# A change to a kernel

A Trainium2 kernel in raw Bass. Each change is traced through the code before it is run; then its result is given, and at the end why.

## The inputs

From the reference program:

~~~python
D_MODEL = 1024
BATCH = 1
SEQ = 256
DEPTH = 1
CHUNK = 64
Q_BLOCK = 128
MIX_WIDTH = D_MODEL
CONV_CH = MIX_WIDTH // 2
CONV_K = 31
N_HEADS = 8
V_HEAD_DIM = (MIX_WIDTH - CONV_CH) // N_HEADS
QK_NOPE_DIM = 64
QK_ROPE_DIM = 32
QK_HEAD_DIM = QK_NOPE_DIM + QK_ROPE_DIM
Q_LORA_RANK = D_MODEL // 4
KV_LORA_RANK = D_MODEL // 8
ROPE_THETA = 10000.0
IN_WIDTH = 2 * CONV_CH + Q_LORA_RANK + KV_LORA_RANK + QK_ROPE_DIM
N_GROUPS = 4
EXPERTS_PER_GROUP = 8
N_EXPERTS = N_GROUPS * EXPERTS_PER_GROUP
TOP_K = 2
D_EXPERT = D_MODEL // 4
EPS = 1e-6
DEPTH_2 = 2
N_MIXERS = 2
N_LRU_LAYERS = (DEPTH_2 + 1) // 2
N_POOL_LAYERS = DEPTH_2 // 2
D_FF = 11 * D_MODEL // 4
D_RNN = 5 * D_MODEL // 4
LRU_HEADS = 16
LRU_HEAD_DIM = D_RNN // LRU_HEADS
CONV_WIDTH = 4
LRU_C = 8.0
POOL_WINDOWS = (2, 4, 8, 16)
POOL_GROUPS = len(POOL_WINDOWS)
POOL_GROUP_DIM = D_MODEL // POOL_GROUPS
PLE_DIM = 256
RMS_EPS = 1e-6
_drawn_inputs = setup_inputs
def setup_inputs(seed=0):
    out = dict(first_inputs(seed))
    for name, value in second_inputs(seed + 1).items():
        if name != "x":
            out[name + "_2"] = value
    return out
def setup_inputs(seed=0):
    import zlib
    import numpy as np
    out = dict(_drawn_inputs(seed))
    spreads = {}
    factors = {'b_ada': 4.516,
     'norm_mix': 8.0,
     'conv_b': 8.0,
     'conv_ln_g': 8.0,
     'conv_ln_b': 8.0,
     'q_a_norm': 8.0,
     'kv_a_norm': 8.0,
     'q_norm': 8.0,
     'k_norm': 8.0,
     'norm_ffn': 7.681,
     'b_group': 8.0,
     'b_expert': 8.0,
     'lru_conv_b_2': 171.584,
     'lru_b_a_2': 200.0,
     'lru_b_x_2': 200.0,
     'pool_b_2': 61.557,
     'ple_norm_2': 175.296,
     'ffn1_norm_2': 8.0,
     'mix_norm_2': 5.638,
     'lru_w_a_2': 46.48,
     'lru_w_x_2': 25.64,
     'lru_a_param_2': 41.112,
     'pool_scale_2': 6.896,
     'ffn2_norm_2': 8.0,
     'lru_w_in_2': 8.0,
     'lru_conv_w_2': 8.0,
     'lru_w_out_2': 8.0,
     'ple_w_gate_2': 2.951}
    for name, (base, spread) in spreads.items():
        noise = np.random.default_rng([zlib.crc32(name.encode()), seed]).standard_normal(out[name].shape)
        drawn = base * np.exp(spread * noise) if base else spread * noise
        out[name] = __import__('jax').numpy.asarray(drawn.astype(out[name].dtype))
    for name, factor in factors.items():
        out[name] = (out[name] * factor).astype(out[name].dtype)
    return out
~~~

## The kernel

This version passes the check below. Parts that the changes do not touch are left out, as marked.

~~~python
from contextlib import ExitStack
import concourse.bass as bass
from concourse import mybir
F32 = mybir.dt.float32
F32R = mybir.dt.float32r
I32 = mybir.dt.int32
ALU = mybir.AluOpType
ACT = mybir.ActivationFunctionType
AX = mybir.AxisListType.X
P = 128
T = 256
TT = T // P
D = 1024
KD = D // P
# ... lines 15 to 27 left out
EXPERTS = GROUPS * PER_GROUP
# ... lines 29 to 34 left out
KR = D_RNN // P
# ... lines 36 to 50 left out
N_PAIRS = EXPERTS // 2 + 4
PER_SET = 4
SETS = N_PAIRS // PER_SET
# ... lines 54 to 65 left out
VEC_B = [("ffn1_norm_2", 16), ("mix_norm_2", 16), ("ffn2_norm_2", 16), ("ple_norm_2", 16),
# ... lines 67 to 73 left out
        self.sem, self.n, self.counts, self.known = sem, 0, {}, False
    def up(self, key=None, by=1):
        self.n += by
        self.counts[key] = self.n
        return by
    def at(self, key):
        return self.counts[key] if self.known else self.counts.get(key, 1)
# ... lines 81 to 87 left out
def weight_stream():
# ... lines 89 to 93 left out
    def units(stage, names, n, index):
        gate, up, down = names
# ... lines 96 to 98 left out
        blocks = [(down, index, k * P, m * P, 1) for m in range(KD) for k in range(n)]
        for j in range(N_DOWN):
            entries.append(((stage, "down", j), blocks[j * PER_LOAD:(j + 1) * PER_LOAD],
# ... lines 102 to 130 left out
def build(nc, a, consts, out):
    ctx = ExitStack()
    with ctx:
# ... lines 134 to 148 left out
        first_unit = E["ffn1_0", "unit", 0]
# ... lines 150 to 156 left out
        xT = sb("xT", [P, KD, T])
        with nc.sbuf_tensor("one_hot", [P, 2, TT, SET], F32R) as one_hot:
            pass
        normed = sb("normed", [P, KR, T])
# ... lines 161 to 166 left out
        with nc.sbuf_tensor("dense_squares", [P, KD, T], F32) as dense_squares:
            pass
        h_hi = sb("h_hi", [P, 2, 2 * T], F32R)
# ... lines 170 to 223 left out
        head, attn, mix, moe = (Stage(signal, n) for n in ("head", "attn", "mix", "moe"))
# ... lines 225 to 229 left out
        ffn = {k: Stage(signal, k) for k in ("ffn1_0", "ffn2_0", "ffn1_1", "ffn2_1")}
# ... lines 231 to 238 left out
        cosT, sinT = normed[:, KD, :], normed[:, KD + 1, :]
# ... lines 240 to 252 left out
        q_sq = normed[:, 0:HEADS, :]
# ... lines 254 to 272 left out
        block_hi, block_lo = (h[:, :, :].rearrange("p a n -> p (a n)") for h in (h_hi, h_lo))
# ... lines 274 to 282 left out
        slot_gate = scratch(N_PAIRS)
# ... lines 284 to 316 left out
        def load_experts(L):
            for e in range(EXPERTS):
                p, b = e // 2, e % 4
                for part in range(3):
# ... lines 321 to 324 left out
                    if p >= 2 and part == 2:
                        L.wait_ge(moe.pe.sem, moe.pe.at(("down", p - 2)))
# ... lines 327 to 329 left out
        def sync_program(L):
            L.dma_start(x_tok, a["x"].rearrange("(t p) d -> p t d", p=P)).then_inc(
                x_in.sem, x_in.up("x", 16))
            for i, (_, _, k, width, _) in enumerate(entries):
                j = i - N_RAW
                if i == E["ffn1_0", "unit", 0]:
                    load_experts(L)
                    L.wait_ge(moe.pe.sem, moe.pe.at(("down", N_PAIRS - 2)))
                if i == E["ffn1_0", "unit", 2]:
                    L.wait_ge(moe.pe.sem, moe.pe.at(("down", N_PAIRS - 1)))
# ... lines 340 to 353 left out
        def tensor_program(T_):
# ... lines 355 to 452 left out
                    last.then_inc(head.pe.sem, head.pe.up(("xT", k // 2)))
            T_.wait_ge(head.act.sem, head.act.at("c"))
            T_.wait_ge(head.dve.sem, head.dve.at(("xT", 0)))
# ... lines 456 to 465 left out
                T_.wait_ge(head.dve.sem, head.dve.at(("xT", g)))
# ... lines 467 to 650 left out
            for t in range(TT):
                dst = bank[1][:, t * 64:t * 64 + NR]
                for k in range(KD):
                    T_.matmul(dst, normed[:, k, t * P:(t + 1) * P], w_route[:, k, :],
# ... lines 655 to 657 left out
            for n in range(4):
# ... lines 659 to 661 left out
                for k in range(4):
                    last = T_.transpose(bank[2 + n][:, k * P:(k + 1) * P],
                                        normed[:, 4 * half + k, t * P:(t + 1) * P], ident)
# ... lines 665 to 728 left out
            def down(p):
# ... lines 730 to 744 left out
                last.then_inc(moe.pe.sem, moe.pe.up(("down", p)))
            def combine(p):
                T_.wait_ge(moe.dve.sem, moe.dve.at(("slot_gate", p)))
                T_.wait_ge(moe.dve.sem, moe.dve.at(("block_lo", p)))
                final = p == N_PAIRS - 1
# ... lines 750 to 771 left out
            for p in range(N_PAIRS):
# ... lines 773 to 783 left out
                down(p)
            combine(N_PAIRS - 1)
            def feed_forward(name, turn=None):
                st = ffn[name]
# ... lines 788 to 814 left out
                for m in range(KD):
                    if m >= 2:
                        T_.wait_ge(st.dve.sem, st.dve.at(("xT", m - 2)))
                    for k in range(N_FF):
                        j, n = divmod(m * N_FF + k, PER_LOAD)
                        i = E[name, "down", j]
# ... lines 821 to 829 left out
                    if m < KD - 1:
                        last.then_inc(st.pe.sem, st.pe.up(("down", m)))
# ... lines 832 to 841 left out
            def embedding(layer):
                st, name, before = ple[layer], f"ple_{layer}", ffn[f"ffn2_{layer}"]
                T_.wait_ge(before.dve.sem, before.dve.at(("p_lo", 1)))
                T_.wait_ge(before.dve.sem, before.dve.at(("xT", KD - 1)))
# ... lines 846 to 856 left out
            feed_forward("ffn1_0")
# ... lines 858 to 904 left out
            feed_forward("ffn2_0", lambda: turn_p(0, ffn["ffn2_0"]))
# ... lines 906 to 941 left out
            feed_forward("ffn2_1", lambda: turn_p(1, ffn["ffn2_1"]))
# ... lines 943 to 948 left out
            for t in range(TT):
                for half in range(2):
                    b = 1 + 2 * t + half
                    for k in range(4):
                        last = T_.transpose(bank[b][:, k * P:(k + 1) * P],
                                            normed[:, 4 * half + k, t * P:(t + 1) * P], ident)
                    last.then_inc(st.pe.sem, st.pe.up(("y", t, half)))
        def scalar_program(S):
# ... lines 957 to 976 left out
            def square(st, src, k, n=KD, key="x"):
                S.activation(squares_of(st)[:, k, :], src[:, k, :], ACT.Square).then_inc(
                    st.act.sem, st.act.up((key, "sq", k)))
            def hi(st, key, k, src):
                S.activation(a_hi[:, k, :], src, ACT.Copy).then_inc(st.act.sem,
                                                                    st.act.up((key, k)))
# ... lines 983 to 997 left out
            for k in range(KD):
                if k % 2 == 0:
                    S.wait_ge(head.dve.sem, head.dve.at(("xT", k // 2)))
                square(head, xT, k)
# ... lines 1002 to 1011 left out
            for k in range(KD):
                S.wait_ge(head.dve.sem, head.dve.at(("h", k)))
                hi(head, "h_hi", k, normed[:, k, :])
# ... lines 1015 to 1095 left out
            for j in range(HEADS // 2):
                S.wait_ge(attn.dve.sem, attn.dve.at(("y", j)))
                hi(attn, "y_hi", KC + j, normed[:, KC + j, :])
# ... lines 1099 to 1101 left out
            for c in range(KC):
# ... lines 1103 to 1105 left out
                square(mix, conv, c, KC, "conv")
            root(mix, "conv")
            for c in range(KC):
# ... lines 1109 to 1114 left out
                hi(mix, "y_hi", c, conv[:, c, :])
            ahead(("out", 2))
            ahead(("out", 3))
            for k in range(KD):
                S.wait_ge(mix.dve.sem, mix.dve.at(("xT", k)))
                if k == 0:
                    S.wait_ge(mix.pe.sem, mix.pe.at(("conv", "sum")))
                square(mix, xT, k)
# ... lines 1123 to 1140 left out
            for p in range(N_PAIRS):
# ... lines 1142 to 1145 left out
                    moe.act.sem, moe.act.up(("silu", p)))
                S.wait_ge(moe.pe.sem, moe.pe.at(("hidden_t", p)))
                if p >= 2:
                    S.wait_ge(moe.pe.sem, moe.pe.at(("down", p - 2)))
                S.activation(hidden_t[p % 2], pair(0)[:, 0, :].rearrange("p (k n) -> p k n", k=2),
                             ACT.Copy).then_inc(moe.act.sem, moe.act.up(("hidden_t", p)))
                if p == N_PAIRS - 1:
                    splits(E["ffn1_0", "unit", 1])
                g, k = p // PER_SET + 1, 2 * (p % PER_SET)
                if g < SETS:
                    copy_chosen(g, k, 0)
                S.wait_ge(moe.pe.sem, moe.pe.at(("down", p)))
                S.wait_ge(moe.dve.sem, moe.dve.at(("slot_gate", p)))
                if p:
                    S.wait_ge(moe.pe.sem, moe.pe.at(("combined", p - 1)))
                for half in range(2):
                    S.activation(block_hi[:, half * 512:(half + 1) * 512], bank[2 + half][:, :],
                                 ACT.Copy, scale=slot_gate[:, p:p + 1]).then_inc(
                        moe.act.sem, moe.act.up(("block_hi", p, half)))
            def scaled_split(st, k, free):
                square(st, xT, k)
                S.wait_ge(st.dve.sem, st.dve.at(("h", k)))
                if k == 0:
                    free()
                hi(st, "h_hi", k, normed[:, k, :])
            def scaled_splits(st, wait_x, free):
                for k in range(KD):
                    wait_x(k)
                    scaled_split(st, k, free)
            def feed_forward(name, then, turn=None):
                st = ffn[name]
                ahead((name, "unit", 0))
                root(st, "x")
                for u in range(N_FF):
                    h, b = hid[:, u % 2, :].rearrange("p (c t) -> p c t", c=2), 2 * (u % 3)
                    S.wait_ge(w_used.sem, w_used.at(E[name, "unit", u]))
                    if u >= 2:
                        S.wait_ge(st.dve.sem, st.dve.at(("hid_lo", u - 2)))
                    S.activation(h, psum[:, b:b + 2, T:2 * T], ACT.Copy).then_inc(
                        st.act.sem, st.act.up(("copied", u)))
                    if u < N_FF - 2:
                        splits(E[name, "unit", u] + 1 + AHEAD)
                    S.wait_ge(st.dve.sem, st.dve.at(("scaled", u)))
                    S.activation(h[:, 0, :], h[:, 0, :], ACT.Silu).then_inc(
                        st.act.sem, st.act.up(("silu", u)))
                    S.wait_ge(st.dve.sem, st.dve.at(("hid", u)))
                    S.activation(h_all[:, u, 0:T], h[:, 0, :], ACT.Copy).then_inc(
                        st.act.sem, st.act.up(("hid_hi", u)))
                for m in range(KD):
                    if m == 0:
                        splits(E[name, "down", 0] + AHEAD)
                    if m < KD - 1:
                        S.wait_ge(st.pe.sem, st.pe.at(("down", m)))
                    else:
                        S.wait_ge(w_used.sem, w_used.at(E[name, "down", N_DOWN - 1]))
                    if m < 2:
                        S.wait_ge(st.dve.sem, st.dve.at(("hid_lo", N_FF - 2 + m)))
                    else:
                        S.wait_ge(st.dve.sem, st.dve.at(("xT", m - 2)))
                    S.activation(hid[:, m % 2, 0:T], bank[6 + m % 2][:, T:2 * T], ACT.Copy,
                                 scale=0.5).then_inc(st.act.sem, st.act.up(("half", m)))
                    S.wait_ge(st.dve.sem, st.dve.at(("xT", m)))
                    then(m)
                    splits(E[name, "down", 0] + (m + 1) * N_FF // PER_LOAD + AHEAD)
                    if m == 4 and turn:
                        turn()
            def turn_p(st):
                for k in range(2):
                    S.wait_ge(st.dve.sem, st.dve.at("pT"))
                    hi(st, "p_hi", KD + k, pT[:, k, :])
            def embedding(layer):
                st, name = ple[layer], f"ple_{layer}"
                ahead((name, "gate", 0))
                ahead((name, "gate", 2))
                root(st, "x")
                for j in range(4):
                    if j == 3:
                        ahead((name, "gate", 3))
                    g = sg[:, 2 * j:2 * j + 2, :]
                    S.wait_ge(st.dve.sem, st.dve.at(("gate", j)))
# ... lines 1226 to 1233 stand in the diff
            S.wait_ge(lru.dve.sem, lru.dve.at("abs"))
            S.activation(lru_e, lru_e, ACT.Exp, scale=-1.0).then_inc(lru.act.sem,
                                                                     lru.act.up("exp"))
            def gelu_pair(j):
                g = lru_gelu[:, 2 * j:2 * j + 2, :]
                w = hid[:, j % 2, :].rearrange("p (c t) -> p c t", c=2)
                S.wait_ge(lru.dve.sem, lru.dve.at(("evac", 5 + j)))
                if j >= 2:
                    S.wait_ge(lru.dve.sem, lru.dve.at(("gelu", j - 2)))
                S.activation(w, g, ACT.Square).then_inc(lru.act.sem, lru.act.up(("g_sq", j)))
                S.wait_ge(lru.act.sem, lru.act.at(("g_sq", j)))
                S.activation(w, w, ACT.Copy, scale=0.044715, bias=1.0).then_inc(
                    lru.act.sem, lru.act.up(("g_poly", j)))
                S.wait_ge(lru.dve.sem, lru.dve.at(("g_cube", j)))
                S.activation(w, w, ACT.Tanh, scale=0.7978845608028654).then_inc(
                    lru.act.sem, lru.act.up(("tanh", j)))
            def scan_gates(half):
                for c in range(half * HALF, (half + 1) * HALF):
                    bk = pair(gate_bank[c])
                    S.wait_ge(lru.pe.sem,
                              lru.pe.at(("gates", min(c + 1, (half + 1) * HALF - 1))))
                    S.activation(normed[:, c, :], bk[:, 0, :], ACT.Sigmoid,
                                 bias=col("lru_b_a_2", c)).then_inc(lru.act.sem,
                                                                    lru.act.up(("r", c)))
                    S.activation(i_of[:, c, :], bk[:, 1, :], ACT.Sigmoid,
                                 bias=col("lru_b_x_2", c)).then_inc(lru.act.sem,
                                                                    lru.act.up(("ig", c)))
            def scan_half(half):
                chunks = range(half * HALF, (half + 1) * HALF)
                rt = normed[:, half * HALF:(half + 1) * HALF, :]
                S.wait_ge(lru.act.sem, lru.act.at(("ig", KR - 1)))
                for c in chunks:
                    S.activation(a_of[:, c, :], normed[:, c, :], ACT.Exp,
                                 scale=log_rate[:, c:c + 1])
                    S.activation(i_of[:, c, :], normed[:, c, :], ACT.Tanh,
                                 scale=lru_z[:, c:c + 1]).then_inc(lru.act.sem,
                                                                   lru.act.up(("th", c)))
                    S.wait_ge(lru.act.sem, lru.act.at(("th", c)))
                    S.activation(normed[:, c, :], a_of[:, c, :], ACT.Square).then_inc(
                        lru.act.sem, lru.act.up(("a_sq", c)))
                S.wait_ge(lru.dve.sem, lru.dve.at(("mult", chunks[-1])))
                S.activation(rt, rt, ACT.Sqrt).then_inc(lru.act.sem, lru.act.up(("root", half)))
                for c in chunks:
                    S.wait_ge(lru.dve.sem, lru.dve.at(("y", c)))
                    if c == 0:
                        S.wait_ge(w_used.sem, w_used.at(E["lru_in", 9]))
                    hi(lru, "y_hi", c, lru_gelu[:, c, :])
            ahead(("lru_in", 0))
            ahead(("lru_in", 2))
            root(lru, "x")
            ahead(("lru_in", 3))
            ahead(("lru_in", 4))
            ahead(("lru_in", 5))
            gelu_pair(0)
            ahead(("lru_in", 6))
            scan_gates(0)
            gelu_pair(1)
            ahead(("lru_in", 7))
            gelu_pair(2)
            ahead(("lru_in", 8))
            scan_gates(1)
            gelu_pair(3)
            ahead(("lru_in", 9))
            gelu_pair(4)
            scan_half(0)
            scan_half(1)
            for j in range(KR // 2):
                ahead(("lru_out", j))
            scaled_splits(ffn["ffn2_0"], lambda k: S.wait_ge(lru.dve.sem, lru.dve.at(("xT", k))),
                          lambda: S.wait_ge(w_used.sem, w_used.at(E["lru_out", KR // 2 - 1])))
            feed_forward("ffn2_0", lambda m: scaled_split(ple[0], m, last_unit("ffn2_0")),
                         lambda: turn_p(ffn["ffn2_0"]))
            embedding(0)
            scaled_splits(ffn["ffn1_1"],
                          lambda k: S.wait_ge(ple[0].dve.sem, ple[0].dve.at(("xT", k // 2))),
                          lambda: S.wait_ge(w_used.sem, w_used.at(E["ple_0", "gate", 3])))
            feed_forward("ffn1_1", lambda m: scaled_split(pool_mix, m, last_unit("ffn1_1")))
            root(pool_mix, "x")
            ahead("pool_w")
            S.wait_ge(pool_mix.dve.sem, pool_mix.dve.at(("x", "roots")))
# ... lines 1314 to 1322 left out
            scaled_splits(ffn["ffn2_1"],
                          lambda k: S.wait_ge(pool_mix.dve.sem, pool_mix.dve.at(("xT", k))),
                          lambda: S.wait_ge(w_used.sem, w_used.at(E["pool_w"])))
            feed_forward("ffn2_1", lambda m: scaled_split(ple[1], m, last_unit("ffn2_1")),
                         lambda: turn_p(ffn["ffn2_1"]))
            embedding(1)
            for k in range(KD):
                S.wait_ge(ple[1].dve.sem, ple[1].dve.at(("xT", k // 2)))
                square(tail, xT, k)
# ... lines 1332 to 1338 left out
        def vector_program(V):
# ... lines 1340 to 1408 left out
                V.wait_ge(head.pe.sem, head.pe.at(("xT", j)))
                V.tensor_copy(xT[:, 2 * j:2 * j + 2, :], pair(1 + j)).then_inc(
                    d.sem, d.up(("xT", j)))
# ... lines 1412 to 1414 left out
            for k in range(0, KD, 2):
                V.tensor_tensor(normed[:, k:k + 2, :], xT[:, k:k + 2, :], rstd2,
                                ALU.mult).then_inc(d.sem, d.up(("normed", k)))
# ... lines 1418 to 1445 left out
            for k in range(KD + 1):
                if k < KD:
                    V.tensor_scalar(normed[:, k, :], normed[:, k, :], gmod[:, 0, k:k + 1],
                                    mod[:, k:k + 1], ALU.mult, ALU.add).then_inc(
                        d.sem, d.up(("h", k)))
                if k:
                    lo(head, "h_lo", k - 1, normed[:, k - 1, :], "h_hi")
# ... lines 1453 to 1507 left out
            for j in range(HEADS // 2):
# ... lines 1509 to 1523 left out
                V.tensor_tensor(q_sq[0:QK, 2 * j:2 * j + 2, :], pair(b2)[0:QK],
                                normed[0:QK, KD + 1:KD + 2, :].to_broadcast([QK, 2, T]),
# ... lines 1526 to 1560 left out
            for j in range(HEADS // 2):
                V.wait_ge(attn.pe.sem, attn.pe.at(("y", j)))
                V.tensor_copy(normed[:, KC + j, :], pair(1 + j)[:, 0, :]).then_inc(
                    d.sem, d.up(("y", j)))
                lo(attn, "y_lo", KC + j, normed[:, KC + j, :], "y_hi")
# ... lines 1566 to 1596 left out
                                           ALU.mult, ALU.add).then_inc(d.sem, d.up(("xT", m)))
# ... lines 1598 to 1601 left out
            for k in range(KD):
                V.scalar_tensor_tensor(normed[:, k, :], xT[:, k, :], gmod[:, 1, k:k + 1], rstd,
                                       ALU.mult, ALU.mult).then_inc(d.sem, d.up(("scaled2", k)))
            for k in range(KD):
                V.wait_ge(d.sem, d.at(("scaled2", k)))
                V.tensor_scalar(normed[:, k, :], normed[:, k, :],
# ... lines 1608 to 1693 left out
                step(V.tensor_scalar(index_f, index_f, float(P), row_no, ALU.mult, ALU.add))
                step(V.tensor_copy(index_i[:, :], index_f), "index")
                step(V.tensor_scalar(first_e, first_e, float(SLOTS), -float(SLOTS), ALU.mult,
                                     ALU.add))
                for t in range(TT):
                    V.tensor_tensor(pr[:, t, :], rank[:, t, :], first_e, ALU.add).then_inc(
                        d.sem, d.up())
                step(V.tensor_scalar(scr, rank, MARK + SLOTS, None, ALU.is_ge))
                step(V.tensor_tensor(pr, pr, scr, ALU.mult))
                for hot, spot_ in ((hot1, spot1), (hot2, spot2)):
                    step(V.tensor_tensor(hot, hot, pr, ALU.mult))
                    step(V.tensor_reduce(spot_, hot, AX, ALU.add))
            def spread_others(g):
                gated, hot = gated_hot[g % 2], one_hot[:, g % 2]
                V.wait_ge(moe.pe.sem, moe.pe.at(("hot_t", PER_SET * (g - 1) - 1)))
                for t in range(TT):
                    step(V.tensor_scalar(gated[:, t, :], slot_no, spot1[:, t, :], gate1[:, t, :],
                                         ALU.is_equal, ALU.mult))
                    step(V.tensor_scalar(spare[:, 0:2, :].rearrange("p a n -> p a n"), slot_no.rearrange(
                        "p (a n) -> p a n", a=2), spot2[:, t, :], gate2[:, t, :], ALU.is_equal,
                        ALU.mult))
                    step(V.tensor_tensor(gated[:, t, :].rearrange("p (a n) -> p a n", a=2),
                                         gated[:, t, :].rearrange("p (a n) -> p a n", a=2), spare,
                                         ALU.add), ("gated", g))
                V.wait_ge(moe.pe.sem, moe.pe.at(("chosen", g - 2, KD - 1)))
                V.tensor_scalar(hot, gated, 0.0, None, ALU.is_gt).then_inc(d.sem, d.up(("hot", g)))
            def copy_chosen(g, k, b):
                V.wait_ge(moe.pe.sem, moe.pe.at(("chosen", g, k)))
                if k == 1 and g >= 2:
                    V.wait_ge(moe.pe.sem, moe.pe.at(("gate_up", PER_SET * (g - 1) - 1)))
                V.tensor_copy(chosen[g % 2][:, k, :], bank[b][:, :]).then_inc(
                    d.sem, d.up(("chosen", g, k)))
            for n in range(4):
                V.wait_ge(moe.act.sem, moe.act.at(("h2_hi", n)))
                at = slice(n % 2 * 512, (n % 2 + 1) * 512)
                V.tensor_tensor(h2_lo[:, n // 2, at], bank[2 + n][:, :],
                                h2_hi[:, n // 2, at].bitcast(F32), ALU.subtract).then_inc(
                    d.sem, d.up(("h2_lo", n)))
            spread_set(0)
            place_others()
            for k in range(1, KD, 2):
                copy_chosen(0, k, k % 4)
            spread_set(1)
            for p in range(N_PAIRS):
                V.wait_ge(moe.pe.sem, moe.pe.at(("hot_t", p)))
                if p >= 2:
                    V.wait_ge(moe.pe.sem, moe.pe.at(("combined", p - 2)))
                V.tensor_scalar(turned_hot[p % 2], pair(1)[:, 0, :], 0.0, None, ALU.is_gt).then_inc(
                    d.sem, d.up())
                V.tensor_reduce(slot_gate[:, p:p + 1], pair(1)[:, 0, :], AX, ALU.max).then_inc(
                    d.sem, d.up(("slot_gate", p)))
                V.wait_ge(moe.act.sem, moe.act.at(("silu", p)))
                V.tensor_tensor(hidden[p % 2], hidden[p % 2], bank[0][:, 2 * P:4 * P],
                                ALU.mult).then_inc(d.sem, d.up(("hidden", p)))
                if p == N_PAIRS - 1:
                    splits(E["ffn1_0", "unit", 1])
                g, k = p // PER_SET + 1, 2 * (p % PER_SET)
                if g < SETS:
                    copy_chosen(g, k + 1, 1)
                V.wait_ge(d.sem, d.n)
                for half in range(2):
                    V.wait_ge(moe.act.sem, moe.act.at(("block_hi", p, half)))
                    if p and half == 0:
                        V.wait_ge(moe.pe.sem, moe.pe.at(("combined", p - 1)))
                    at = slice(half * 512, (half + 1) * 512)
                    V.scalar_tensor_tensor(block_lo[:, at], bank[2 + half][:, :],
                                           slot_gate[:, p:p + 1], block_hi[:, at].bitcast(F32),
                                           ALU.mult, ALU.subtract).then_inc(
                        d.sem, d.up(("block_lo", p)))
                if p % PER_SET == PER_SET - 1 and g + 1 < SETS:
                    if g + 1 < LAST_SET:
                        spread_set(g + 1)
                    else:
                        spread_others(g + 1)
            def add_banks(st, key, factor):
                for m in range(KD):
                    if m < 6:
                        V.wait_ge(st.pe.sem, st.pe.at((key, m // 2)))
                    else:
                        V.wait_ge(w_used.sem, w_used.at(E[key]))
# ... lines 1774 to 1784 stand in the diff
                if k:
                    lo(st, "h_lo", k - 1, normed[:, k - 1, :], "h_hi")
                if k == KD - 1:
                    lo(st, "h_lo", k, normed[:, k, :], "h_hi")
            def scaled_splits(st, wait_x, gain):
                for k in range(KD):
                    wait_x(k)
                    scaled_split(st, k, gain)
            def gain_of(name, layer):
                return lambda k: col(name, layer * KD + k)
            def feed_forward(name, then, turn=None):
                st, d = ffn[name], ffn[name].dve
                def add(u):
                    h, b = hid[:, u % 2, :].rearrange("p (c t) -> p c t", c=2), 2 * (u % 3)
                    V.wait_ge(st.act.sem, st.act.at(("copied", u)))
                    V.tensor_tensor(h, psum[:, b:b + 2, 0:T], h, ALU.add).then_inc(
                        d.sem, d.up(("added", u)))
                def hidden_lo(u):
                    V.wait_ge(st.act.sem, st.act.at(("hid_hi", u)))
                    V.tensor_tensor(h_all[:, u, T:2 * T], hid[:, u % 2, 0:T],
                                    h_all[:, u, 0:T].bitcast(F32), ALU.subtract).then_inc(
                        d.sem, d.up(("hid_lo", u)))
                ahead((name, "unit", 0))
                sum_squares_start(st, "x", KD, 6)
                add(0)
                sum_squares_end(st, "x", 7)
                for u in range(N_FF):
                    h = hid[:, u % 2, :].rearrange("p (c t) -> p c t", c=2)
                    if u:
                        hidden_lo(u - 1)
                        add(u)
                    V.wait_ge(d.sem, d.n)
                    V.tensor_tensor(h, h, rstd2, ALU.mult).then_inc(d.sem, d.up(("scaled", u)))
                    if u < N_FF - 2:
                        splits(E[name, "unit", u] + 1 + AHEAD)
                    V.wait_ge(st.act.sem, st.act.at(("silu", u)))
                    V.wait_ge(d.sem, d.n)
                    V.tensor_tensor(h[:, 0, :], h[:, 0, :], h[:, 1, :], ALU.mult).then_inc(
                        d.sem, d.up(("hid", u)))
                hidden_lo(N_FF - 1)
                for m in range(KD):
                    if m == 0:
                        splits(E[name, "down", 0] + AHEAD)
                    V.wait_ge(st.act.sem, st.act.at(("half", m)))
                    V.scalar_tensor_tensor(xT[:, m, :], bank[6 + m % 2][:, 0:T], 0.5, xT[:, m, :],
                                           ALU.mult, ALU.add).then_inc(d.sem, d.up())
                    V.wait_ge(d.sem, d.n)
                    V.tensor_tensor(xT[:, m, :], xT[:, m, :], hid[:, m % 2, 0:T],
                                    ALU.add).then_inc(d.sem, d.up(("xT", m)))
                    V.wait_ge(d.sem, d.n)
                    then(m)
                    splits(E[name, "down", 0] + (m + 1) * N_FF // PER_LOAD + AHEAD)
                    if m == 4 and turn:
                        turn()
            def turn_p(st):
                V.wait_ge(st.pe.sem, st.pe.at("pT"))
                V.tensor_copy(pT, pair(2)).then_inc(st.dve.sem, st.dve.up("pT"))
                for k in range(2):
                    lo(st, "p_lo", KD + k, pT[:, k, :], "p_hi")
                st.dve.counts["p_lo", 1] = st.dve.n
            def embedding(layer):
                st, name, before = ple[layer], f"ple_{layer}", ffn[f"ffn2_{layer}"]
                d = st.dve
                ahead((name, "gate", 0))
                sum_squares_start(st, "x", KD, 3)
                ahead((name, "gate", 2))
                sum_squares_end(st, "x", 3)
                def start(j):
                    V.wait_ge(w_used.sem, w_used.at(E[name, "gate", max(j, 1)]))
                    V.wait_ge(d.sem, d.n)
                    V.tensor_tensor(sg[:, 2 * j:2 * j + 2, :], pair(j), rstd2,
                                    ALU.mult).then_inc(d.sem, d.up(("gate", j)))
                def end(j):
                    g, x2 = sg[:, 2 * j:2 * j + 2, :], xT[:, 2 * j:2 * j + 2, :]
                    V.wait_ge(st.act.sem, st.act.at(("gate", j)))
                    if j < 3:
                        V.wait_ge(st.pe.sem, st.pe.at(((name, "proj"), j)))
                    else:
                        V.wait_ge(w_used.sem, w_used.at(E[name, "proj"]))
                    V.tensor_tensor(g, g, pair(4 + j), ALU.mult).then_inc(d.sem,
                                                                          d.up(("proj", j)))
                    V.wait_ge(d.sem, d.n)
                    V.tensor_tensor(x2, x2, g, ALU.add).then_inc(d.sem, d.up(("xT", j)))
                for j in range(4):
                    if j == 3:
                        ahead((name, "gate", 3))
                    start(j)
# ... lines 1872 to 1879 stand in the diff
            def chain(ins, key=None):
                ins.then_inc(lru.dve.sem, lru.dve.up(key))
                V.wait_ge(lru.dve.sem, lru.dve.n)
            chain(V.tensor_scalar(lru_v, param, -1.0, None, ALU.mult))
            chain(V.tensor_tensor(lru_e, lru_v, param, ALU.max), "abs")
            V.wait_ge(lru.act.sem, lru.act.at("exp"))
            chain(V.tensor_scalar(lru_z, lru_e, 2.0, None, ALU.add))
            chain(V.reciprocal(lru_z, lru_z))
            chain(V.tensor_tensor(lru_z, lru_z, lru_e, ALU.mult))
            chain(V.tensor_tensor(lru_z2, lru_z, lru_z, ALU.mult))
            chain(V.tensor_scalar(log_rate, lru_z2, 1.0 / 17, 1.0 / 15, ALU.mult, ALU.add))
            for n in (13, 11, 9, 7, 5, 3, 1):
                chain(V.tensor_tensor(log_rate, log_rate, lru_z2, ALU.mult))
                chain(V.tensor_scalar(log_rate, log_rate, 1.0 / n, None, ALU.add))
            chain(V.tensor_tensor(log_rate, log_rate, lru_z, ALU.mult))
            chain(V.tensor_scalar(lru_v, lru_v, 0.0, None, ALU.max))
            chain(V.scalar_tensor_tensor(log_rate, log_rate, 2.0, lru_v, ALU.mult, ALU.add))
            chain(V.tensor_scalar(lru_z, log_rate, LRU_C, None, ALU.mult))
            chain(V.tensor_scalar(log_rate, log_rate, -LRU_C, None, ALU.mult), "rates")
            def evacuate(n, b, dst, key):
                V.wait_ge(w_used.sem, w_used.at(E["lru_in", key]))
                V.tensor_tensor(dst, pair(b), rstd2, ALU.mult).then_inc(d.sem, d.up(("evac", n)))
            def convolve(c):
                V.wait_ge(d.sem, d.n)
                V.tensor_scalar(lru_xc[:, c, :], normed[:, c, :], col("lru_conv_w_2", 3 * KR + c),
                                col("lru_conv_b_2", c), ALU.mult, ALU.add).then_inc(
                    d.sem, d.up(("conv", c)))
                for k in range(3):
                    shift = 3 - k
                    V.wait_ge(d.sem, d.n)
                    V.scalar_tensor_tensor(
                        lru_xc[:, c, shift:], normed[:, c, 0:T - shift],
                        col("lru_conv_w_2", k * KR + c), lru_xc[:, c, shift:],
                        ALU.mult, ALU.add).then_inc(d.sem, d.up(("conv", c)))
            def gelu_cube(j):
                w = hid[:, j % 2, :].rearrange("p (c t) -> p c t", c=2)
                V.wait_ge(lru.act.sem, lru.act.at(("g_poly", j)))
                V.tensor_tensor(w, w, lru_gelu[:, 2 * j:2 * j + 2, :], ALU.mult).then_inc(
                    d.sem, d.up(("g_cube", j)))
            def gelu_end(j):
                g = lru_gelu[:, 2 * j:2 * j + 2, :]
                w = hid[:, j % 2, :].rearrange("p (c t) -> p c t", c=2)
                V.wait_ge(lru.act.sem, lru.act.at(("tanh", j)))
                V.scalar_tensor_tensor(g, w, 1.0, g, ALU.add, ALU.mult).then_inc(
                    d.sem, d.up(("gelu", j)))
            def scan_gates(half):
                for c in range(half * HALF, (half + 1) * HALF):
                    V.wait_ge(lru.act.sem, lru.act.at(("ig", c)))
                    V.tensor_tensor(lru_xc[:, c, :], lru_xc[:, c, :], i_of[:, c, :],
                                    ALU.mult).then_inc(d.sem, d.up(("gated", c)))
            def scan_half(half):
                chunks = range(half * HALF, (half + 1) * HALF)
                for c in chunks:
                    V.wait_ge(lru.act.sem, lru.act.at(("a_sq", c)))
                    V.scalar_tensor_tensor(normed[:, c, :], normed[:, c, :], 1.0, i_of[:, c, :],
                                           ALU.add, ALU.mult).then_inc(d.sem, d.up(("mult", c)))
                V.wait_ge(lru.act.sem, lru.act.at(("root", half)))
                for c in chunks:
                    V.tensor_tensor(lru_xc[:, c, :], lru_xc[:, c, :], normed[:, c, :],
                                    ALU.mult).then_inc(d.sem, d.up())
                    V.wait_ge(d.sem, d.n)
                    V.tensor_tensor_scan(normed[:, c, :], a_of[:, c, :], lru_xc[:, c, :],
                                         0.0, ALU.mult, ALU.add).then_inc(d.sem, d.up())
                    V.wait_ge(d.sem, d.n)
                    V.scalar_tensor_tensor(lru_gelu[:, c, :], lru_gelu[:, c, :], 0.5,
                                           normed[:, c, :], ALU.mult, ALU.mult).then_inc(
                        d.sem, d.up(("y", c)))
                    if c > chunks[0]:
                        lo(lru, "y_lo", c - 1, lru_gelu[:, c - 1, :], "y_hi")
                lo(lru, "y_lo", c, lru_gelu[:, c, :], "y_hi")
            ahead(("lru_in", 0))
            sum_squares_start(lru, "x", KD, 3)
            ahead(("lru_in", 2))
            sum_squares_end(lru, "x", 3)
            V.wait_ge(d.sem, d.n)
            evacuate(0, 0, normed[:, 0:2, :], 1)
            evacuate(1, 1, normed[:, 2:4, :], 1)
            convolve(0)
            convolve(1)
            evacuate(2, 2, normed[:, 4:6, :], 2)
# ... lines 1960 to 1962 left out
            evacuate(3, 3, normed[:, 6:8, :], 3)
            ahead(("lru_in", 4))
            convolve(4)
            evacuate(4, 0, normed[:, 8:10, :], 4)
# ... lines 1967 to 1998 left out
            scaled_splits(ffn["ffn2_0"], lambda k: V.wait_ge(lru.dve.sem, lru.dve.at(("xT", k))),
                          gain_of("ffn2_norm_2", 0))
            feed_forward("ffn2_0", lambda m: scaled_split(ple[0], m, gain_of("ple_norm_2", 0)),
                         lambda: turn_p(ffn["ffn2_0"]))
            embedding(0)
            scaled_splits(ffn["ffn1_1"],
                          lambda k: V.wait_ge(ple[0].dve.sem, ple[0].dve.at(("xT", k // 2))),
                          gain_of("ffn1_norm_2", 1))
            feed_forward("ffn1_1", lambda m: scaled_split(pool_mix, m, gain_of("mix_norm_2", 1)))
# ... lines 2008 to 2024 left out
                    d.sem, d.up(("xT", k)))
                V.wait_ge(d.sem, d.n)
            scaled_splits(ffn["ffn2_1"],
                          pooled, gain_of("ffn2_norm_2", 1))
            feed_forward("ffn2_1", lambda m: scaled_split(ple[1], m, gain_of("ple_norm_2", 1)),
                         lambda: turn_p(ffn["ffn2_1"]))
# ... lines 2031 to 2034 left out
            for k in range(KD):
                V.scalar_tensor_tensor(normed[:, k, :], xT[:, k, :], col("final_norm_2", k), rstd,
                                       ALU.mult, ALU.mult).then_inc(tail.dve.sem,
                                                                    tail.dve.up(("y", k)))
        def gpsimd_program(G):
# ... lines 2040 to 2077 left out
            for j in range(HEADS // 2):
# ... lines 2079 to 2082 left out
                G.tensor_tensor(qj, qj, normed[0:QK, KD:KD + 1, :].to_broadcast([QK, 2, T]),
# ... lines 2084 to 2091 left out
            for b in range(EXPERTS, 2 * N_PAIRS):
                G.wait_ge(moe.pe.sem, moe.pe.at(("down", b // 2 - 2)))
# ... lines 2094 to 2102 left out
            add_squares(ffn["ffn1_0"])
            add_squares(lru)
            add_squares(ffn["ffn2_0"])
            load_p(0, ffn["ffn2_0"])
            add_squares(ple[0])
            add_squares(ffn["ffn1_1"])
            st = pool_mix
            G.wait_ge(ple[0].dve.sem, ple[0].dve.at(("xT", 3)))
# ... lines 2111 to 2122 left out
            add_squares(ffn["ffn2_1"])
            load_p(1, ffn["ffn2_1"])
# ... lines 2125 to 2168 left out
        at = 0
# ... lines 2170 to 2178 left out
def expert_rows(inputs):
    import numpy as np
    gate, up, down = (np.asarray(inputs[n]).reshape((EXPERTS,) + np.shape(inputs[n])[-2:])
                      for n in ("w_gate_e", "w_up_e", "w_down_e"))
    both = np.concatenate([gate, up], axis=2).reshape(EXPERTS, KD, P, 2 * CW)
    down = down.reshape(EXPERTS, 2, P, D)
    return np.concatenate([both.transpose(0, 2, 1, 3).reshape(EXPERTS * P, 2 * SLOT),
                           down.transpose(0, 2, 1, 3).reshape(EXPERTS * P, SLOT)], axis=1)
# ... lines 2187 to 2233 left out
        at = 0
# ... lines 2235 to 2256 left out
~~~

## The check

Each version is built for the chip and then run in the instruction-level simulator with its race detector on. The run must end, and the outputs must be finite and agree with the reference within bounds. A version can fail by a data race, a semaphore race, a deadlock, NaN or inf, wrong values, a read of memory that it has not written, or a refusal by the build. The simulator fills memory that was never written with NaN and refuses most reads of bytes that still belong to an earlier tile.

## Change 1, to the kernel above

~~~diff
--- before.py
+++ after.py
@@ -1226,8 +1226,16 @@
                     S.activation(g, g, ACT.Sigmoid).then_inc(st.act.sem, st.act.up(("gate", j)))
             def last_unit(name):
                 return lambda: S.wait_ge(w_used.sem, w_used.at(E[name, "unit", N_FF - 1]))
-            scaled_splits(ffn["ffn1_0"], lambda k: S.wait_ge(moe.dve.sem, moe.dve.at(("xT", k))),
-                          lambda: S.wait_ge(moe.pe.sem, moe.pe.at(("down", N_PAIRS - 1))))
+            st = ffn["ffn1_0"]
+            S.wait_ge(moe.pe.sem, moe.pe.at(("down", N_PAIRS - 1)))
+            for k in range(KD):
+                S.wait_ge(st.dve.sem, st.dve.at(("h", k)))
+                hi(st, "h_hi", k, normed[:, k, :])
+                if k == 1:
+                    S.wait_ge(moe.pe.sem, moe.pe.at(("y", KD // 2 - 1)))
+                    square(st, xT, 0)
+                if k:
+                    square(st, xT, k)
             feed_forward("ffn1_0", lambda m: scaled_split(lru, m, last_unit("ffn1_0")))
             S.dma_start(arena[:, 0:2 * KR * BAND], a["bands"]).then_inc(band_in.sem,
                                                                        band_in.up("all", 16))
@@ -1774,11 +1782,12 @@
                     V.scalar_tensor_tensor(xT[:, m, :], pair(4 + m // 2)[:, m % 2, :], factor(m),
                                            xT[:, m, :], ALU.mult, ALU.add).then_inc(
                         st.dve.sem, st.dve.up(("xT", m)))
-            for m in range(KD):
+            def add_experts(m):
                 V.wait_ge(moe.pe.sem, moe.pe.at(("y", m // 2)))
                 V.scalar_tensor_tensor(xT[:, m, :], pair(4 + m // 2)[:, m % 2, :],
                                        mod[:, 5 * KD + m:5 * KD + m + 1], xT[:, m, :], ALU.mult,
-                                       ALU.add).then_inc(d.sem, d.up(("xT", m)))
+                                       ALU.add).then_inc(moe.dve.sem, moe.dve.up(("xT", m)))
+                V.wait_ge(moe.dve.sem, moe.dve.n)
             def scaled_split(st, k, gain):
                 V.tensor_scalar(normed[:, k, :], xT[:, k, :], gain(k), None, ALU.mult).then_inc(
                     st.dve.sem, st.dve.up(("h", k)))
@@ -1872,8 +1881,7 @@
                     if j:
                         end(j - 1)
                 end(3)
-            scaled_splits(ffn["ffn1_0"], lambda k: V.wait_ge(moe.dve.sem, moe.dve.at(("xT", k))),
-                          gain_of("ffn1_norm_2", 0))
+            scaled_splits(ffn["ffn1_0"], add_experts, gain_of("ffn1_norm_2", 0))
             feed_forward("ffn1_0", lambda m: scaled_split(lru, m, gain_of("mix_norm_2", 0)))
             d = lru.dve
             param = cols_of("lru_a_param_2", KR)
~~~

### Trace

1. Hunks in order.
- Scalar: `scaled_splits(ffn["ffn1_0"], ...)` is opened out. The wait on `("down", N_PAIRS - 1)` comes first. Per k there is a wait on `("h", k)`, then `hi` into `a_hi`. At k = 1 there is a wait on `("y", 3)` and `square` 0, and then `square` k for k >= 1.
- Vector: the loop `for m in range(KD)` that added expert banks 4 to 7 into `xT` becomes `add_experts(m)`, now with a wait on `moe.dve.n`.
- Vector: `add_experts` replaces the wait lambda in `scaled_splits`, so add, gain multiply and `lo` now interleave per chunk.

2. Names and counts. `d.up(("xT", m))` becomes `moe.dve.up(("xT", m))`. At its old place `d` served the MoE stage, since the replaced wait asks for `moe.dve.at(("xT", k))`. Between the old loop and the new call the printed lines hold only definitions, so increments keep their order on `moe.dve`. `d = lru.dve` follows after. The key `("y", KD // 2 - 1)` is `("y", 3)`, which vector already uses for m = 6, 7. Operands are unchanged in kind and legal: the multiply-add has one PSUM tensor, one SBUF tensor and a pointer scalar.

3. Scalar increments on `ffn["ffn1_0"].act`. Before: sq0, hi0, sq1, hi1, ... Now: hi0, hi1, sq0, sq1, hi2, sq2, ..., hi7, sq7. Each of the 16 appears once. One engine makes them all, and the thresholds come from `counts`, filled in program order. A wait for sq0 is now 3 instead of 1, and hi0 is 1. No other engine increments this stage counter in the printed lines, so no threshold is met by a foreign increment.

4. Is `xT` complete when scalar squares it, now that the `moe.dve` wait is gone? Vector for k: the add increments `moe.dve`, `V.wait_ge(moe.dve.sem, moe.dve.n)`, then `V.tensor_scalar(normed[:, k, :], xT[:, k, :] ...)` increments `("h", k)`. Scalar waits for `("h", k)` before `square` k, and square 0 follows h1, which follows h0. The chain add, wait, multiply, increment, wait orders the read. The new vector wait also supplies the same-engine read-after-write order that the Trainium skill's VectorE page says the pipeline drain does not give.

5. What did the old order protect? Vector formerly did all eight adds before h0, so h0 implied y0 to y3. Now h0 implies y0 only. Three kinds of memory are touched earlier: `normed`, `a_hi`/`a_lo`, and possibly the squares.

6. Squares. `dense_squares` is [128, 8, 256] fp32, 8192 bytes per partition, released just before `h_hi` (2 * 512 * 4 = 4096 bytes) is allocated, so it appears to lie over `h_hi` and its successor, presumably `h_lo`. These are `block_hi` and `block_lo`, operands of the final `combine`. Square k covers bytes 1024k to 1024k + 1023. Without an extra wait, square 1 at k = 1 would come after h1, which implies y0 only, while combine could still read columns 256 to 511. The new line `S.wait_ge(moe.pe.sem, moe.pe.at(("y", KD // 2 - 1)))` stands before square 0, so all combine reads have completed before any square is written. The vector's own reads of `block_hi` precede h0 in completion too, through `block_lo`, combine and y0. Whether or not `squares_of(ffn1_0)` selects this buffer, the wait covers it.

7. `normed`. `one_hot` was allocated and released at the address of `normed`. Its size depends on the omitted `SET`. Its readers are the `chosen` matmuls, and the final set is gathered before its pairs run. h0 is written after y0, and PE matmuls complete in program order, so those reads are over. The hot transposes are over as well. Can combine's `turned_hot` lie in `normed[:, 0:8]`? Its definition is left out, and no printed line places it there. Vector itself writes `turned_hot` for later pairs while `one_hot` is live in that range, so a place disjoint from the live `one_hot` is needed.

8. `a_hi` and `a_lo`. The old `free` for these was `("down", N_PAIRS - 1)`; it now stands before hi0. The first `lo` waits for `("h_hi", 0)`, hence for that same event. Would a combine operand, `turned_hot`, overlap `a_hi` or `a_lo`? Before, the full set of y waits hid this. The definitions are omitted, so this stays the open risk; nothing printed shows an overlap.

9. PSUM. Add 0 reads bank 4 while PE may be writing bank 5, as the earlier loop also permitted through the same y key. What could overwrite banks 6 and 7 before adds 4 to 7? The sum of squares uses bank 6 (`sum_squares_start(st, "x", KD, 6)`), then 7. GpSimd's sum needs sq7, which follows h7, which follows add 7. Feed-forward unit 0 uses banks 0 and 1, unit 1 banks 2 and 3, unit 2 banks 4 and 5. A finished unit 0 needs h_lo 7, so unit 2 in order comes after every add. PE's issue order inside the units is omitted; only interleaving unit 2 into the first k trips would break this.

10. Can the waits form a circle? PE's final combine waits for `slot_gate` and `block_lo`, both produced before the adds. Scalar k = 0: h0, hi0. Vector k = 1: y0, add, h1, then `lo` 0 waits hi0, already issued. Scalar k = 1: h1, hi1, then y3, which needs only PE. Middle trip k = 4: vector waits y2, add, h4, then hi3; scalar gave hi3 after h3. Last: h7, `lo` 6 needs hi6, `lo` 7 needs hi7, and hi7 needs h7. No circle.

11. GpSimd `add_squares(ffn["ffn1_0"])` waits on square keys that still exist, in the same ascending order. The local `st` in the scalar program is shadowed by parameters in `square`, `hi` and the helpers and by a local in `feed_forward`, and later calls pass stages explicitly.

12. Weighing. The riskiest new accesses are the early `a_hi`/`a_lo`/`normed` writes beside the tail of the final combine, and the squares over the block buffers. The latter is closed by the new `("y", 3)` wait, the former by the `down` wait as far as the lines show. The residual doubt is where `turned_hot` lies. The forecast is that the version passes.

Verdict before the run: it passes the check (chance of passing: 82 in 100).

### Result

The version passed the check. It also gave the right result on a Trainium2 chip.

## Why change 1 passed

A near version failed with a data race:

~~~text
RaceCondition: Single-core race (core 0)
WRITE(dense_squares) without proper synchronization with prior op READ(h_hi) which is PE instruction #1990, but this WRITE is only synchronized with PE instructions through #1989.
Prior Instruction I-3261 :  PE Matmult out=[dt.float32@psum_set+2560:[[4096, 128], [1, 256]]] in=[dt.float32r@a_both_set+4352:[[5120, 128], [1, 256]], dt.float32r@h_hi_set+256:[[1024, 128], [1, 128]]] start_tensor_calc=False stop_tensor_calc=False tile_size=(128, 128) tile_position=(0, 0) 
[cut]
~~~

From that version to this one:

~~~diff
--- before.py
+++ after.py
@@ -1227,6 +1227,14 @@
             def last_unit(name):
                 return lambda: S.wait_ge(w_used.sem, w_used.at(E[name, "unit", N_FF - 1]))
-            scaled_splits(ffn["ffn1_0"], lambda k: S.wait_ge(moe.dve.sem, moe.dve.at(("xT", k))),
-                          lambda: S.wait_ge(moe.pe.sem, moe.pe.at(("down", N_PAIRS - 1))))
+            st = ffn["ffn1_0"]
+            S.wait_ge(moe.pe.sem, moe.pe.at(("down", N_PAIRS - 1)))
+            for k in range(KD):
+                S.wait_ge(st.dve.sem, st.dve.at(("h", k)))
+                hi(st, "h_hi", k, normed[:, k, :])
+                if k == 1:
+                    S.wait_ge(moe.pe.sem, moe.pe.at(("y", KD // 2 - 1)))
+                    square(st, xT, 0)
+                if k:
+                    square(st, xT, k)
             feed_forward("ffn1_0", lambda m: scaled_split(lru, m, last_unit("ffn1_0")))
             S.dma_start(arena[:, 0:2 * KR * BAND], a["bands"]).then_inc(band_in.sem,
~~~

The easiest break is the squares buffer. `dense_squares` is released just before `h_hi` is allocated, and the message shows that they share bytes: the last `combine` reads `h_hi` as its stationary operand.

With `add_experts` inside the splits, the vector engine's add for chunk 1 needs only `("y", 0)`. In the near version the scalar engine still ran `scaled_splits` with the `("xT", k)` wait, so `square` 1 could start then. Square 1 writes elements 256 to 511. The blamed matmul reads `h_hi_set+256`, 128 elements, and writes PSUM at element 2560, which is 5 * 512, bank 5. That is chunk 2, under `("y", 1)`. Square 1 is likely the write named; the message gives only its buffer.

Here `S.wait_ge(moe.pe.sem, moe.pe.at(("y", KD // 2 - 1)))` stands before `square(st, xT, 0)`, so every square follows the last y increment. `hi` 0 and `hi` 1 stay ahead of it and write `a_hi`, not the squares.

The deciding rule comes from the message: a write over shared bytes must be ordered after the PE read itself, and #1989 is one instruction short. In the kernel before the change, all eight adds preceded the first `("h", k)`, but square 0 could start after `("xT", 0)`, with only y0 behind it. The `("xT", 1)` wait of square 1 also implies only y0; the protection was the scalar wait on `("h", 0)` that stands before square 1.

The trace in hindsight. The forecast was right, and step 6 decided it: square 1 with only y0 behind it would meet reads of columns 256 to 511, and the `("y", 3)` wait closes that. In the earlier kernel, square 0 overlapped only columns covered by y0. Square 1 then came after the scalar wait on `("h", 0)`, which followed all eight adds.

Step 12 is false in "the former by the `down` wait": the last `combine` comes after `down(N_PAIRS - 1)`. The message shows it reading `a_both_set+4352`, 256 elements, which is block 17 of 20. Each chunk's `a_hi` part is followed by its `a_lo` part, so that is the `a_lo` of chunk 8, and `hi` and `lo` write only chunks 0 to 7 here.

This answers the doubt in steps 7 and 8 about `turned_hot`. Steps 7 to 9 rested on left-out lines; the pass finds no race there.

To carry over. When a loop that waited for all of a producer's results is merged into per-chunk work, list each later write that relied on the first chunk implying all of them. Check those writes against buffers sharing their bytes, element range by element range.
